# A change to a kernel

A Trainium2 kernel in Tile. Each change is traced through the code before it is run; then its result is given, and at the end why.

## The inputs

From the reference program:

~~~python
D_MODEL = 1024
BATCH = 1
SEQ = 1024
DEPTH = 1
DEC_BATCH = 8
DEC_SEQ = 1
PAST_LEN = 8192
PAGE_SIZE = 128
D_MIX = D_MODEL
D_GDN = D_MIX // 2
D_SGU = D_MIX - D_GDN
GDN_HEADS = 4
GDN_DK = D_GDN // GDN_HEADS
GDN_DV = D_GDN // GDN_HEADS
GDN_CHUNK = 64
CONV_W = 4
D_QKV = 3 * D_GDN
SGU_HEADS = 4
SGU_DH = D_SGU // SGU_HEADS
SGU_CHUNK = 128
D_FF = 4 * D_MODEL
D_PLE = 256
D_IN = D_QKV + D_GDN + 2 * GDN_HEADS + 2 * D_SGU
EPS = 1e-6
kernel_name = 'hybrid_gdn_chunkmlp_decode_step'
_first_inputs = setup_inputs
_narrow_inputs = setup_inputs
~~~

The reference program's inputs, by name, type and shape:

~~~text
x_prompt: float32 [1, 1024, 1024]
x_sample: float32 [8, 1, 1024]
state_conv: float32 [1, 8, 3, 1536]
state_gdn: float32 [1, 8, 4, 128, 128]
p_prompt: float32 [1, 1, 1024, 256]
p_sample: float32 [1, 8, 1, 256]
g_mix: float32 [1, 1024]
w_in: float32 [1, 1024, 3080]
w_conv: float32 [1, 4, 1536]
a_log: float32 [1, 4]
dt_bias: float32 [1, 4]
gdn_norm: float32 [1, 128]
sgu_ln_g: float32 [1, 512]
sgu_ln_b: float32 [1, 512]
w_s: float32 [1, 4, 128, 128]
b_s: float32 [1, 4, 128]
w_out: float32 [1, 1024, 1024]
g_ff: float32 [1, 1024]
w_up: float32 [1, 1024, 4096]
w_down: float32 [1, 4096, 1024]
g_ple: float32 [1, 1024]
w_ple: float32 [1, 256, 1024]
w_ple_gate: float32 [1, 1024, 1024]
g_final: float32 [1024]
~~~

## The kernel

This version passes the check below. Parts that the changes do not touch are left out, as marked.

~~~python
from contextlib import ExitStack
from itertools import islice
import concourse.bass as bass
import concourse.tile as tile
from concourse import mybir
from concourse._compat import with_exitstack
from concourse.masks import make_identity
F32 = mybir.dt.float32
F32R = mybir.dt.float32r
I32 = mybir.dt.int32
AF = mybir.ActivationFunctionType
ALU = mybir.AluOpType
PSUM = bass.MemoryType.PSUM
DRAM = bass.MemoryType.DRAM
P = 128
T = 1024
TS = 8
NT = T + TS
D = 1024
KD = D // P
NH = 4
NU = T // P
DPLE = 256
EPS = 1e-6
PRI = 1000
# ... lines 26 to 40 stand in the diff
CONV = 10
KK = 15.02
MRG = 2.32
INV = 49.38
RB_W = 10.0
ROW0 = 2.5
ROW = 2.5
FIN0 = 5.0
# ... lines 49 to 51 left out
LATE = 1
# ... lines 53 to 106 left out
):
    nc = tc.nc
    V, S, G, PE, SY = nc.vector, nc.scalar, nc.gpsimd, nc.tensor, nc.sync
    def pool(name, bufs=1, space=None, side=None):
        kw = {} if space is None else {"space": space}
        if side is not None:
            kw["side"] = side
        if space is not DRAM:
            kw["reuse_waits"] = "tile"
        return tc.tile_pool(name=name, bufs=bufs, **kw)
    cst = ctx.enter_context(pool("cst", side="right"))
    wst = ctx.enter_context(pool("wst", 1, side="right"))
    wsp = ctx.enter_context(pool("wsp", RING, side="right"))
    dram = ctx.enter_context(pool("dram", 1, DRAM))
    slx = ctx.enter_context(ExitStack())
# ... lines 122 to 124 left out
    ident = cst.tile([P, P], F32, name="ident")
    make_identity(nc, ident)
    ones = cst.tile([P, P], F32, name="ones")
    G.memset(ones, 1.0)
    def f32(ap):
        return ap.bitcast(F32)
    def split(dst_hi, dst_lo, src, hi_eng, lo_eng):
        if hi_eng is S:
            S.copy(dst_hi, src)
# ... lines 134 to 139 stand in the diff
    def form(src, hi_eng=S, lo_eng=V):
        hi = wsp.tile([P, 512], F32R, tag="whi", name="whi").rearrange("p (a b) -> p a b", a=4)
        lo = wsp.tile([P, 512], F32R, tag="wlo", name="wlo").rearrange("p (a b) -> p a b", a=4)
        if len(src.shape) == 4:
            a = src.shape[1]
            split(hi.rearrange("p (a c) b -> p a c b", a=a), lo.rearrange("p (a c) b -> p a c b", a=a), src, hi_eng, lo_eng)
        else:
            split(hi, lo, src, hi_eng, lo_eng)
        return hi, lo
    def load_w(src, lo_eng=V, prio=PRI, by_m=False):
        st = wst.tile([P, 1024], F32, tag="st", name="st")
        with tc.high_priority(prio):
            if by_m:
# ... lines 153 to 155 left out
                parts = [v[:, :, j, :] for j in range(2)]
            else:
                v = st.rearrange("p (a b) -> p a b", a=8)
                SY.dma_start(v, src)
                parts = [v[:, 4 * j : 4 * j + 4, :] for j in range(2)]
            return [form(x, lo_eng=lo_eng) for x in parts]
    def by_k(w, j):
        return [w[k // 4][j][:, k % 4, :] for k in range(KD)]
    gps = [None]
    def gemm_steps(whi, wlo, xs, evac, blocks=range(NB), sizes=BLK):
        nk = len(whi)
        for n in blocks:
            o, w = sizes[n]
            ps = gps[0].tile([P, BW], F32, tag="g", name="g")
            for k in range(nk):
                xh, xl = xs[k][0][:, o : o + w], xs[k][1][:, o : o + w]
                PE.matmul(ps[:, :w], lhsT=whi[k], rhs=xh, start=(k == 0), stop=False)
                PE.matmul(ps[:, :w], lhsT=wlo[k], rhs=xh, start=False, stop=False)
                PE.matmul(ps[:, :w], lhsT=whi[k], rhs=xl, start=False, stop=(k == nk - 1))
                if k == nk - 1:
                    with tc.high_priority(PRI):
                        evac(ps, n, o, w)
                yield 3 * w * 0.000425
    clock = [0.0]
    tasks = []
    def spawn(gen, delay=0.0):
        tasks.append([clock[0] + delay, gen])
# ... lines 183 to 189 left out
    def weave(main):
        for cost in main:
            clock[0] += cost
            wake()
# ... lines 194 to 208 left out
    def rsqrt_act(pl, out, a, tag):
# ... lines 210 to 214 left out
        V.scalar_tensor_tensor(t, in0=r, scalar=-0.5, in1=a, op0=ALU.mult, op1=ALU.mult)
        V.tensor_mul(t, t, r)
        V.scalar_tensor_tensor(out, in0=t, scalar=1.5, in1=r, op0=ALU.add, op1=ALU.mult)
    xfm_d = dram.tile([KD, P, NT], F32, name="xfm_d")
    row_d = dram.tile([16, 1152], F32, name="row_d")
    gc_d = dram.tile([NH, T], F32, name="gc_d")
    rb_d = dram.tile([NH, T], F32, name="rb_d")
    inv_d = dram.tile([2, NH, 4, NU, 32, 32], F32, name="inv_d")
    ck_d = dram.tile([NH, NU, P, 5, P], F32, name="ck_d")
# ... lines 224 to 230 stand in the diff
        ra1 = mix.enter_context(pool("ra1"))
        sr = mix.enter_context(pool("sr"))
        RA = [(ra1 if i < 8 else ra2).tile([P, NT], F32R, name=f"ra{i}") for i in range(16)]
        mc = mix.enter_context(pool("mc"))
        sm = mix.enter_context(pool("sm", 2))
        def pst(name, shape=(P, 512), tag="pp", bufs=PP):
            return pss.tile(list(shape), F32, tag=tag, bufs=bufs, name=name)
# ... lines 238 to 241 left out
        xt = []
        def load_x(c):
            tg, nb = (("kt", 1), ("vt", 1), ("dt", 1), ("va", 1), ("at", 2), ("at", 2), ("sf", 2), ("sf", 2), ("kp", 1))[c]
            t = sr.tile([P, NT], F32, tag=tg, bufs=nb, name="xt")[:, :D]
# ... lines 246 to 265 left out
        ps = prx.tile([P, 81], F32, tag="rB", bufs=1, name="vT")
        PE.transpose(ps, vrow, ident[:81, :81])
        V.tensor_copy(vec, ps)
        gmix, gff, gple, gfin = (vec[:, 8 * i : 8 * i + 8] for i in range(4))
# ... lines 270 to 272 left out
        G.affine_select(triu, ones, pattern=[[1, P]], compare_op=ALU.is_ge, fill=0.0, base=0, channel_multiplier=-1)
# ... lines 274 to 322 left out
        xs = [(RA[2 * k], RA[2 * k + 1]) for k in range(KD)]
# ... lines 324 to 326 left out
        pss = mix.enter_context(pool("pss", 1, PSUM))
# ... lines 328 to 423 left out
            def evac(ps, n, o, w):
                S.copy(pre[:, 3 + o : 3 + o + w], ps[:, :w])
# ... lines 426 to 446 left out
        gated = []
# ... lines 448 to 457 left out
            ssf = sm.tile([P, 2 * NU], F32, tag="ss", name="ssf")
# ... lines 459 to 490 left out
            at = sr.tile([P, T], F32, tag="at", bufs=2, name="at")
# ... lines 492 to 628 left out
                s2 = tn.tile([P, P], F32, tag="st", bufs=2, name="st")
# ... lines 630 to 647 left out
            f = sm.tile([P, NU], F32, tag="of", bufs=4, name="of")
# ... lines 649 to 654 left out
        def gdn_out(h, z):
# ... lines 656 to 660 left out
            for u0 in (0, 4):
                cs = slice(u0 * P, u0 * P + 512)
                o = tn.tile([P, 512], F32, tag="sq", bufs=2, name="oh")
                SY.dma_start(o, or_d[h, :, cs])
                with tc.high_priority(PRI):
                    V.tensor_mul(v3(o), v3(o), f[:, u0 : u0 + 4, None].to_broadcast([P, 4, P]))
                yield OUTW
                ps = transposes(o, 0, "oT")
                V.scalar_tensor_tensor(z[:, cs], in0=ps, scalar=gdnn, in1=z[:, cs], op0=ALU.mult, op1=ALU.mult)
                yield 1.0
# ... lines 671 to 678 stand in the diff
            at = yield from gdn_gates(h, kq)
            sf = yield from gdn_inverse(h, at)
            while len(scanned) < h or "values" not in gs[h]:
                yield 0.5
            yield from gdn_scan(h, gs[h], sf)
            scanned.append(h)
        def values(h, vf):
# ... lines 686 to 706 left out
            def evac(ps, n, o, w):
                S.activation(t[:, o : o + w], ps[:, :w], func)
# ... lines 709 to 809 left out
                vc = tn.tile([P, NH, P], F32, tag="sq", bufs=2, name="vc")
# ... lines 811 to 839 left out
            wsn = sr.tile([P, NT], F32, tag="at", bufs=2, name="wsn")[:, :512].rearrange("p (h s) -> p h s", h=NH)
# ... lines 841 to 868 left out
        us = []
# ... lines 870 to 889 left out
                    z = sr.tile([P, NT], F32, tag="at", bufs=2, name="z")
                yield from unit_to(z, AF.Silu)
                spawn(gdn_out(h, z), GO)
        with tc.manual_schedule(engines={mybir.EngineType.PE}):
# ... lines 894 to 896 left out
            for r4 in range(0, 32, 8):
                ub = sr.tile([P, 8, P], F32, tag="va", name="ub")
                SY.dma_start(ub, us_d[r4 : r4 + 8, :].partition_broadcast(P))
                sv3 = load_s0(r4 // TS)
                G.tensor_mul(sv3, sv3, egf[:, r4 : r4 + 8, None].to_broadcast([P, 8, P]))
                G.tensor_mul(ub, ub, kq_s[:, r4 : r4 + 8, 0:1].to_broadcast([P, 8, P]))
                G.tensor_add(sv3, sv3, ub)
# ... lines 904 to 917 stand in the diff
            out_plan = [out_src(half, m) for half in range(2) for m in range(4)]
            wq_out = [load_w(out_plan.pop(0), by_m=True)]
            def out_half(half, done):
                xs = [(RA[8 * half + 2 * k], RA[8 * half + 2 * k + 1]) for k in range(4)]
                sizes = QBLK if half else BLK
                for m in range(4):
                    ws = wq_out.pop(0)
# ... lines 925 to 932 left out
                    if half == 0:
                        for j in range(2):
                            yield from steps(j, range(NB))
                    else:
                        for tp in range(2):
                            for j in range(2):
                                yield from steps(j, (2 * tp, 2 * tp + 1))
                            done(m, tp)
# ... lines 941 to 966 stand in the diff
        weaving.__enter__()
# ... lines 968 to 1003 stand in the diff
            with tc.high_priority(PRI):
                ra = wst.tile([P, 2, 4, P], F32, tag="st", name="ra")
                rb = [tp.tile([P, 4, P], F32, tag="rb", bufs=4, name="rb") for _ in range(2)]
                a11, a22, a21, a12 = ra[:, 0], ra[:, 1], *rb
                for a, u, half in ((a11, 0, 0), (a22, 1, 1), (a21, 1, 0), (a12, 0, 1)):
                    SY.dma_start(a, up_quarter(2 * p + u, half))
            yield form(a11)
# ... lines 1011 to 1014 left out
            s2 = tp.tile([P, 4, P], F32, tag="sb", bufs=1, name="s2")
# ... lines 1016 to 1020 left out
            yield form(a12)
            s4 = tp.tile([P, 4, P], F32, tag="sa", bufs=1, name="s4")
            G.tensor_sub(s4, a12, s2)
            yield form(s4)
    def up_stage():
        source = up_forms()
        forms = [next(source) for _ in range(RING)]
        for p in range(16):
# ... lines 1029 to 1101 stand in the diff
    with tc.manual_schedule(engines={mybir.EngineType.PE}):
        spawn(up_rows())
# ... lines 1104 to 1231 stand in the diff
        y = y_prompt[0, c * P : (c + 1) * P, :] if c < NU else y_sample[:, 0, :]
        if a == 0:
            S.activation(yo[:r, 0:512], ps[:r], AF.Copy, scale=tok[:r, c : c + 1])
# ... lines 1235 to 1277 stand in the diff
                y_out(c, a, yt(c, a, pss, "s2"), tok, yo)
                yield YT
    gated = []
# ... lines 1281 to 1300 stand in the diff
                yo = wst.tile([P, D], F32, tag="st", name="yo")
            for a in range(2):
                y_out(c, a, yts[c, a], tok, yo)
_INS = [
    "x_prompt", "x_sample", "state_conv", "state_gdn", "p_prompt", "p_sample", "g_mix", "w_in", "w_conv", "a_log",
    "dt_bias", "gdn_norm", "sgu_ln_g", "sgu_ln_b", "w_s", "b_s", "w_out", "g_ff", "w_up", "w_down", "g_ple", "w_ple",
    "w_ple_gate", "g_final",
# ... lines 1308 to 1311 left out
def kernel(**inputs):
# ... lines 1313 to 1318 left out
    for name in _INS:
        a = _np.ascontiguousarray(inputs[name])
        arrays[f"in_{name}"] = a
        args.append(nc.dram_tensor(f"in_{name}", a.shape, mybir.dt.from_np(a.dtype), kind="ExternalInput").ap())
    for i, shape in enumerate(_OUTS):
        args.append(nc.dram_tensor(f"out_{i}", shape, F32, kind="ExternalOutput").ap())
# ... lines 1325 to 1328 left out
~~~

## The check

Each version is built for the chip and then run in the instruction-level simulator with its race detector on. The run must end, and the outputs must be finite and agree with the reference within bounds. A version can fail by a data race, a semaphore race, a deadlock, NaN or inf, wrong values, a read of memory that it has not written, or a refusal by the build. The simulator fills memory that was never written with NaN and refuses most reads of bytes that still belong to an earlier tile. Tile gives a tile its slot at its first write; tiles of one tag take their slots in the order in which the code first writes them, while other ready work may be reordered; a deadlock over slots is found when the kernel is built.

## Change 1, to the kernel above

~~~diff
--- before.py
+++ after.py
@@ -26,15 +26,15 @@
 BLK = [(0, 384), (384, 384), (768, 264)]
 BW = 384
 NB = len(BLK)
-HB = NT // 4
-QBLK = [(i * HB, HB) for i in range(4)]
-STEPS = (("P1", 0, "A", True), ("P4", 6, "C", True), ("P5", 3, "D", True), ("P6", 5, "A", False),
-         ("P7", 4, "B", True), ("P2", 2, "A", True), ("P3", 1, "D", False))
-FREE = [x[1] for x in STEPS]
+WT = (256, 260)
+QBLK = [(0, 256), (256, 256), (512, 260), (772, 260)]
+TOFF = (0, 256)
+STEPS = (("P1", "A", True), ("P4", "C", True), ("P5", "D", True), ("P6", "A", False),
+         ("P7", "B", True), ("P2", "A", True), ("P3", "D", False))
 TURN0 = [(0, 0), (1, 0), (0, 1), (2, 0), (1, 1), (2, 1)] + [(i, t) for i in range(3, 7) for t in range(2)]
 TURN = [(i, t) for i in range(7) for t in range(2)]
 RING = 4
-DBLK = (2, 2, 4, 4, 4, 4, 4, 4, 4)
+DSTEPS = (("P1", 0), ("P5", 4), ("P6", 5), ("P7", 6), ("P4", 3), ("P2", 1), ("P3", 2))
 PP = 3
 XF = 6
 HOP = 1.34
@@ -134,6 +134,14 @@
         else:
             hi_eng.tensor_copy(dst_hi, src)
         lo_eng.tensor_sub(dst_lo, src, f32(dst_hi))
+    def permuted(dst, src, o, w):
+        c = min(o + w, 768)
+        out = [(dst[:, o:c], src[:, o:c])] if o < c else []
+        if o + w > 768:
+            out.append((dst[:, 772:1028], src[:, 768:1024]))
+            out.append((dst[:, 512:1032].rearrange("p (a b) -> p a b", a=2)[:, :, 256:260],
+                        src[:, T:NT].rearrange("p (a b) -> p a b", a=2)))
+        return out
     def split_gain(dst, src, gain):
         S.activation(dst[0], src, AF.Copy, scale=gain)
         V.scalar_tensor_tensor(dst[1], in0=src, scalar=gain, in1=f32(dst[0]), op0=ALU.mult, op1=ALU.subtract)
@@ -224,7 +232,8 @@
     us_d = dram.tile([32, P], F32, name="us_d")
     or_d = dram.tile([NH, P, T], F32, name="or_d")
     vs_d = dram.tile([NH, P, NT], F32, name="vs_d")
-    h_d = dram.tile([32, P, 2, NT], F32, name="h_d")
+    f_d = dram.tile([4, 7, P, 8 * 258], F32, name="f_d")
+    x1_d = dram.tile([KD, P, NT], F32, name="x1_d")
     psx = ctx.enter_context(ExitStack())
     gps[0] = psx.enter_context(pool("psg", 6 - PP, PSUM))
     with ExitStack() as mix:
@@ -671,8 +680,8 @@
             while not x_used:
                 yield 0.5
             for o, w in BLK:
-                b = slice(o, o + w)
-                split(RA[8 + 2 * h][:, b], RA[9 + 2 * h][:, b], z[:, b], S, V)
+                for (hi, src), (lo, _) in zip(permuted(RA[8 + 2 * h], z, o, w), permuted(RA[9 + 2 * h], z, o, w)):
+                    split(hi, lo, src, S, V)
         def chain(h, kq):
             while not gated:
                 yield 0.5
@@ -904,14 +913,16 @@
                 SY.dma_start(gdn_sample[0, :, r4 // TS].rearrange("t k v -> k t v"), sv3)
             for o, w in BLK:
                 for h in range(NH):
-                    split(RA[2 * h][:, o : o + w], RA[2 * h + 1][:, o : o + w], us[h][:, o : o + w], S, V)
+                    for (hi, src), (lo, _) in zip(permuted(RA[2 * h], us[h], o, w), permuted(RA[2 * h + 1], us[h], o, w)):
+                        split(hi, lo, src, S, V)
             X1 = [sl.tile([P, NT], F32, tag="pre", bufs=2, name="x1") for _ in range(2)]
             for _ in range(2):
                 xk = sl.tile([P, 2, NT], F32, tag="kq", bufs=2, name="x1")
                 X1 += [xk[:, 0, :], xk[:, 1, :]]
             X1 += [sl.tile([P, NT], F32, tag="fo", bufs=2, name="x1") for _ in range(2)]
             for m in range(KD):
-                SY.dma_start(X1[m], xfm_d[m])
+                for dst, src in permuted(X1[m], xfm_d[m], 0, NT):
+                    SY.dma_start(dst, src)
             def out_src(half, m):
                 r0 = 512 * (1 - half)
                 return w_out[0, r0 : r0 + 512, :].rearrange("(k p) (j m c) -> m p k j c", p=P, j=2, c=P)[m]
@@ -941,26 +952,29 @@
             weave(out_half(0, None))
             drain()
         mix.close()
-        fst = ctx.enter_context(pool("fst"))
-        FB = fst.tile([P, 14, 8 * HB], F32R, name="fb")
-        Q = fst.tile([P, 8, HB], F32, name="q8")
+        fx = ExitStack()
+        fst = fx.enter_context(pool("fst"))
+        FB = [(fst.tile([P, 4, 4128], F32R, name="fb"), 3), (fst.tile([P, 3, 4128], F32R, name="fa"), 0)]
+        qst = fx.enter_context(pool("qst"))
+        Q = qst.tile([P, 8 * 260], F32, name="q8")
         def xform(k, tp):
-            H2 = HB // 2
-            cells = FB[:, 7 * tp : 7 * tp + 7, :]
+            w = WT[tp]
+            h2 = w // 2
             for s in range(2):
-                q = Q[:, 4 * s : 4 * s + 4, :].rearrange("p a (b c) -> p (a b) c", b=2)
+                q = Q[:, 1040 * s : 1040 * s + 8 * h2].rearrange("p (a b) -> p a b", a=8)
                 with tc.high_priority(2 * PRI):
-                    for i in range(2):
-                        x = X1[k + 4 * i][:, 2 * HB * tp : 2 * HB * tp + 2 * HB].rearrange("p (a b) -> p a b", a=2)
-                        S.activation(q[:, 2 * i : 2 * i + 2], x[:, :, H2 * s : H2 * s + H2],
-                                     AF.Copy, scale=gff[:, k + 4 * i : k + 4 * i + 1])
-                    G.tensor_sub(q[:, 4:6], q[:, 0:1].to_broadcast([P, 2, H2]), q[:, 1:3])
-                    G.tensor_sub(q[:, 6], q[:, 2], q[:, 4])
-                    G.tensor_sub(q[:, 7], q[:, 3], q[:, 6])
-                    hi = cells[:, :, HB * k + H2 * s : HB * k + H2 * s + H2]
-                    lo = cells[:, :, HB * (k + 4) + H2 * s : HB * (k + 4) + H2 * s + H2]
-                    S.copy(hi, q[:, 1:8])
-                    V.tensor_sub(lo, q[:, 1:8], f32(hi))
+                    for i, slots in ((0, q[:, 0:8:7]), (1, q[:, 5:7])):
+                        x = X1[k + 4 * i][:, 512 * tp : 512 * tp + 2 * w].rearrange("p (a b) -> p a b", a=2)
+                        S.activation(slots, x[:, :, h2 * s : h2 * s + h2], AF.Copy, scale=gff[:, k + 4 * i : k + 4 * i + 1])
+                    G.tensor_sub(q[:, 2:5:2], q[:, 7:8].to_broadcast([P, 2, h2]), q[:, 0:7:6])
+                    G.tensor_sub(q[:, 3], q[:, 6], q[:, 2])
+                    G.tensor_sub(q[:, 1], q[:, 5], q[:, 3])
+                    c0 = 2048 * tp + w * k + h2 * s
+                    for fb, i0 in FB[::-1]:
+                        hi, lo = fb[:, :, c0 : c0 + h2], fb[:, :, c0 + 4 * w : c0 + 4 * w + h2]
+                        qi = q[:, i0 : i0 + fb.shape[1]]
+                        S.copy(hi, qi)
+                        V.tensor_sub(lo, qi, f32(hi))
         def up_quarter(u, half):
             return w_up[0, 512 * half : 512 * half + 512, u * P : u * P + P].rearrange("(k p) m -> p k m", p=P)
         weaving = tc.manual_schedule(engines={mybir.EngineType.PE, mybir.EngineType.Pool})
@@ -968,36 +982,44 @@
         weave(out_half(1, xform))
     ra2x.close()
     psx.close()
-    x1p = ctx.enter_context(pool("x1p", side="right"))
-    rr = x1p.tile([P, NT], F32, name="rr")
-    def tok_stat(ss, power, chunks=range(NU + 1), more=None):
+    def chunk(v, c):
+        return v[:, :, 512:516] if c == NU else v[:, c // 2 % 2, TOFF[c // 4] + c % 2 * P : TOFF[c // 4] + c % 2 * P + P]
+    def tok_sums(ps, ss, chunks, more=None):
+        for c in chunks:
+            r = P if c < NU else TS
+            v = chunk(ss, c)
+            if c == NU:
+                s8 = tp.tile([P, 2, 4], F32, tag="s8", bufs=1, name="s8")
+                V.tensor_copy(s8, v)
+                v = s8.rearrange("p a b -> p (a b)")
+            PE.matmul(ps[:r, c : c + 1], lhsT=v, rhs=ones[:, 0:1], start=True, stop=not more)
+            if more:
+                PE.matmul(ps[:r, c : c + 1], lhsT=more[c], rhs=ones[:, 0:1], start=False, stop=True)
+    def tok_mean(tok, ps, chunks):
+        for c0 in sorted({c // 2 * 2 for c in chunks if c < NU}):
+            V.tensor_scalar(tok[:, c0 : c0 + 2], ps[:, c0 : c0 + 2], 1.0 / D, EPS, op0=ALU.mult, op1=ALU.add)
+        if NU in chunks:
+            V.tensor_scalar(tok[:TS, 8:9], ps[:TS, 8:9], 1.0 / D, EPS, op0=ALU.mult, op1=ALU.add)
+    def tok_stat(ss, chunks=range(NU + 1), more=None):
         ps = pss.tile([P, 16], F32, tag="s2", name="ms")
         tok = tp.tile([P, 9], F32, tag="tok", bufs=2, name="tok")
         V.memset(tok, 1.0)
-        for c in chunks:
-            r = P if c < NU else TS
-            PE.matmul(ps[:r, c : c + 1], lhsT=ss[:, c * P : c * P + r], rhs=ones[:, 0:1], start=True, stop=not more)
-            if more:
-                d = (c - more[1]) * P
-                PE.matmul(ps[:r, c : c + 1], lhsT=more[0][:, d : d + r], rhs=ones[:, 0:1], start=False, stop=True)
-        tok_power(tok, ps, power, chunks, more)
+        tok_sums(ps, ss, chunks, more)
+        tok_mean(tok, ps, chunks)
+        (rsqrt_act if more else rsqrt)(tp, tok[:, :], tok[:, :], "rp")
         return tok
-    def tok_power(tok, ps, power, chunks, fast=None):
-        c0, c1 = chunks[0], min(chunks[-1] + 1, NU)
-        V.tensor_scalar(tok[:, c0:c1], ps[:, c0:c1], 1.0 / D, EPS, op0=ALU.mult, op1=ALU.add)
-        if chunks[-1] == NU:
-            V.tensor_scalar(tok[:TS, 8:9], ps[:TS, 8:9], 1.0 / D, EPS, op0=ALU.mult, op1=ALU.add)
-        if power != 1:
-            (rsqrt_act if fast else rsqrt)(tp, tok[:, :], tok[:, :], "rp")
-    def row_stat(tok, out, i, ps):
+    def row_put(tok, i, ps):
         PE.transpose(ps[:9, :], tok, ident)
         row = tp.tile([9, P], F32, tag="row", bufs=1, name="row")
         V.tensor_copy(row, ps[:9, :])
         SY.dma_start(row_d[i : i + 1, :].rearrange("o (a b) -> (o a) b", a=9), row)
-        SY.dma_start(out, row_d[i, :NT].partition_broadcast(P))
+    def row_get(out, i):
+        for t in range(2):
+            SY.dma_start(out[:, :, TOFF[t] : TOFF[t] + 256],
+                         row_d[i, 512 * t : 512 * t + 512].rearrange("(a b) -> a b", a=2).partition_broadcast(P))
+        SY.dma_start(out[:, :, 512:516], row_d[i, T:NT].rearrange("(a b) -> a b", a=2).partition_broadcast(P))
     ust = ExitStack()
     tp = ust.enter_context(pool("ut", 2, side="right"))
-    th = ust.enter_context(pool("th", 2, side="right"))
     pu = ust.enter_context(pool("pu", 1, PSUM))
     def up_forms():
         for p in range(16):
@@ -1029,73 +1051,86 @@
             bank, u1, u2, u3 = {}, {}, {}, {}
             turn = TURN if p else TURN0
             for n, (i, t) in enumerate(turn):
-                name, f, b, first = STEPS[i]
+                name, b, first = STEPS[i]
                 wh, wl = forms[7 * p + i]
+                w = WT[t]
                 if first:
-                    bank[b, t] = pu.tile([P, 512], F32, tag=f"{b}{t}", name=b)[:, :HB]
+                    bank[b, t] = pu.tile([P, 512], F32, tag=f"{b}{t}", name=b)[:, :w]
                 ps = bank[b, t]
-                x = FB[:, 7 * t + f, :].rearrange("p (j k c) -> p j k c", j=2, c=HB)
+                fb, i0 = FB[i < 3]
+                x = fb[:, i - i0, 2048 * t : 2048 * t + 8 * w].rearrange("p (j k c) -> p j k c", j=2, c=w)
                 for k in range(4):
                     for j, (a, c) in enumerate(((wh, 0), (wl, 0), (wh, 1))):
                         PE.matmul(ps, lhsT=a[:, k, :], rhs=x[:, c, k, :], start=(first and k == 0 and j == 0),
                                   stop=(k == 3 and j == 2), skip_group_check=True)
                     if k < 3:
-                        yield 3 * HB * 0.000455
+                        yield 3 * w * 0.000455
                 if (i, t) not in turn[n + 1 :] and (i, 1 - t) not in turn[n + 1 :]:
-                    forms += [w for w in (next(source, None),) if w]
-                q = Q[:, 4 * t : 4 * t + 4, :]
+                    forms += [f for f in (next(source, None),) if f]
+                q = Q[:, 1024 * t : 1024 * t + 4 * w].rearrange("p (a b) -> p a b", a=4)
                 with tc.high_priority(PRI):
                     if name == "P1":
-                        u1[t] = tp.tile([P, HB], F32, tag="u1", name="u1")
+                        u1[t] = tp.tile([P, 260], F32, tag="u1", name="u1")[:, :w]
                         S.copy(u1[t], ps)
                     elif name == "P6":
-                        u2[t] = tp.tile([P, HB], F32, tag="u2", name="u2")
+                        u2[t] = tp.tile([P, 260], F32, tag="u2", name="u2")[:, :w]
                         S.copy(u2[t], ps)
                     elif name == "P7":
-                        u3[t] = tp.tile([P, HB], F32, tag="u3", name="u3")
+                        u3[t] = tp.tile([P, 260], F32, tag="u3", name="u3")[:, :w]
                         V.tensor_add(u3[t], u2[t], ps)
                         V.tensor_add(q[:, 2], u3[t], bank["D", t])
-                        V.tensor_add(q[:, 3], u3[t], bank["C", t])
+                        V.tensor_add(q[:, 1], u3[t], bank["C", t])
                     elif name == "P2":
-                        V.tensor_add(q[:, 1], u1[t], ps)
+                        V.tensor_add(q[:, 0], u1[t], ps)
                     elif name == "P3":
-                        V.tensor_add(q[:, 0], u2[t], ps)
-                if name == "P7":
-                    hidden(2 * p + 1, t, q[:, 2:4])
-                elif name == "P3":
-                    hidden(2 * p, t, q[:, 0:2])
-                yield 3 * HB * 0.000455
-    def hidden(u, t, q):
-        S.activation(q, q, AF.Relu)
-        hs = th.tile([P, 2, 2 * HB], F32R, tag="hs", name="hs")
-        v = hs.rearrange("p j (a b) -> p j a b", a=2)
-        S.activation(v[:, 0], q, AF.Square)
-        G.tensor_mul(q, q, q)
-        V.tensor_sub(v[:, 1], q, f32(v[:, 0]))
-        SY.dma_start(h_d[u, :, :, 2 * HB * t : 2 * HB * t + 2 * HB], f32(hs))
+                        V.tensor_add(q[:, 3], u2[t], ps)
+                if name in ("P7", "P3"):
+                    for func in (AF.Relu, AF.Square):
+                        v = q[:, 1:3] if name == "P7" else q[:, 0:4:3]
+                        S.activation(v, v, func)
+                if name == "P3":
+                    dforms(p, t, q)
+                yield 3 * w * 0.000455
+    def dforms(p, t, q):
+        w = WT[t]
+        tt = tp.tile([P, 4 * 260], F32, tag="tt", name="tt")[:, : 4 * w].rearrange("p (a b) -> p a b", a=4)
+        G.tensor_sub(tt[:, 1:4:2], q[:, 3:4].to_broadcast([P, 2, w]), q[:, 0:3:2])
+        G.tensor_sub(tt[:, 2], q[:, 2], tt[:, 1])
+        G.tensor_sub(tt[:, 0], q[:, 1], tt[:, 2])
+        c0 = 1024 * t + w * (p % 4)
+        SY.dma_start(f_d[p // 4, 0:3, :, c0 : c0 + w].rearrange("f p c -> p f c"), q[:, 0:3])
+        SY.dma_start(f_d[p // 4, 3:7, :, c0 : c0 + w].rearrange("f p c -> p f c"), tt)
     def up_rows():
         tok = tp.tile([P, 9], F32, tag="tok", bufs=2, name="tok")
         V.memset(tok, 1.0)
-        for o, w in ((0, 256), (256, 256), (512, 256), (768, 264)):
-            ss = tp.tile([P, 264], F32, tag="sq0", bufs=1, name="ssu")
-            S.activation(ss[:, :w], X1[0][:, o : o + w], AF.Square)
+        for m in range(KD):
+            SY.dma_start(x1_d[m], X1[m])
+            yield 3.0
+        for t in range(2):
+            w = 2 * WT[t]
+            b = slice(512 * t, 512 * t + w)
+            ss = tp.tile([P, 520], F32, tag="sq0", bufs=1, name="ssu")
+            S.activation(ss[:, :w], X1[0][:, b], AF.Square)
             for m in range(1, KD):
-                q = tp.tile([P, 264], F32, tag="sq1", bufs=1, name="qu")
-                S.activation(q[:, :w], X1[m][:, o : o + w], AF.Square)
+                q = tp.tile([P, 520], F32, tag="sq1", bufs=1, name="qu")
+                S.activation(q[:, :w], X1[m][:, b], AF.Square)
                 G.tensor_add(ss[:, :w], ss[:, :w], q[:, :w])
                 yield 5.0
             yield 5.0
             ps = pu.tile([P, 512], F32, tag="B0", name="ms")
-            chunks = range(o // P, (o + w + P - 1) // P)
-            for c in chunks:
-                r = P if c < NU else TS
-                PE.matmul(ps[:r, c : c + 1], lhsT=ss[:, c * P - o : c * P - o + r], rhs=ones[:, 0:1], start=True, stop=True)
+            v = ss[:, :w].rearrange("p (a b) -> p a b", a=2)
+            for c in range(4 * t, 4 * t + 4):
+                PE.matmul(ps[:, c : c + 1], lhsT=v[:, c // 2 % 2, c % 2 * P : c % 2 * P + P], rhs=ones[:, 0:1], start=True, stop=True)
+            if t:
+                s8 = tp.tile([P, 2, 4], F32, tag="s8", bufs=1, name="s8")
+                V.tensor_copy(s8, v[:, :, 256:260])
+                PE.matmul(ps[:TS, 8:9], lhsT=s8.rearrange("p a b -> p (a b)"), rhs=ones[:, 0:1], start=True, stop=True)
             with tc.high_priority(PRI):
-                tok_power(tok, ps, 1, chunks)
+                tok_mean(tok, ps, range(4 * t, 4 * t + 4 + t))
             yield 5.0
         V.reciprocal(tok, tok)
         yield ROW
-        row_stat(tok, rr, 1, pu.tile([P, 512], F32, tag="B0", name="msT")[:, :P])
+        row_put(tok, 1, pu.tile([P, 512], F32, tag="B0", name="msT")[:, :P])
     up = up_stage()
     weave(islice(up, 4 * len(TURN0)))
     weaving.__exit__(None, None, None)
@@ -1104,128 +1139,244 @@
         weave(up)
         drain()
     ust.close()
+    fx.close()
+    slx.close()
+    pacc = ctx.enter_context(pool("pacc", side="right"))
+    ACC = pacc.tile([P, 2, 2, 4, 516], F32, name="acc")
+    ss = pacc.tile([P, 2, 516], F32, name="ss")
+    sq = pacc.tile([P, 516], F32, name="sq")
+    dx = ExitStack()
+    dst = dx.enter_context(pool("dst", side="right"))
+    dac = dx.enter_context(pool("dac", side="right"))
+    psd = dx.enter_context(pool("psd", 8, PSUM))
+    acc = {"P1": ACC[:, 0, 0], "P6": ACC[:, 0, 1], "P7": ACC[:, 1, 0], "P5": ACC[:, 1, 1]}
+    for name in ("P4", "P2", "P3"):
+        acc[name] = dac.tile([P, 4, 516], F32, name=f"acc_{name}")
+    xst = ctx.enter_context(pool("xst"))
+    XS = {(ab, 0): [xst.tile([P, 4, 516], F32R, name=f"xs{ab}{i}") for i in range(2)] for ab in range(2)}
+    rr = xst.tile([P, 2, 516], F32, name="rr")
+    dlx = ExitStack()
+    dl = dlx.enter_context(pool("dl"))
+    HC = [None, [dl.tile([P, 2064], F32R, name=f"h1{i}") for i in range(2)]]
+    AC = {"A12": dl.tile([P, 2064], F32, name="a12")}
+    dl.tile([P, 1032], F32, name="gap")
+    for name in ("A22", "A21"):
+        AC[name] = dl.tile([P, 2064], F32, name=name.lower())
+    HC[0] = [dl.tile([P, 2064], F32R, name=f"h0{i}") for i in range(2)]
+    AC["A11"] = dl.tile([P, 2064], F32, name="a11")
+    raw = dl.tile([P, 2064], F32, name="raw")
+    seq = [(j, i) for j in range(4) for i in range(7)]
+    def load_raw(n):
+        if n < len(seq):
+            j, i = seq[n]
+            SY.dma_start(raw, f_d[j, DSTEPS[i][1]])
+    def split_raw(n):
+        if n < len(seq):
+            hi, lo = HC[n % 2]
+            with tc.high_priority(PRI):
+                for c in (slice(0, 1024), slice(1024, 2064)):
+                    S.copy(hi[:, c], raw[:, c])
+                    V.tensor_sub(lo[:, c], raw[:, c], f32(hi[:, c]))
+    def load_a(j, name):
+        s, half = int(name[2]) - 1, int(name[1]) - 1
+        src = w_down[0, 1024 * j : 1024 * j + 1024, :].rearrange("(k s p) m -> s p k m", s=2, p=P)[s]
+        with tc.high_priority(PRI):
+            SY.dma_start(AC[name][:, :2048].rearrange("p (k m) -> p k m", k=4), src[:, :, half * 512 : half * 512 + 512])
+    def a_of(name, p):
+        return AC[name][:, :2048].rearrange("p (k m) -> p k m", k=4)[:, :, p * P : p * P + P]
+    def down_forms():
+        for j in range(4):
+            sums = dst.tile([P, 4, 4, P], F32, tag="s", name="sums")
+            for name, _ in DSTEPS:
+                for p in range(4):
+                    with tc.high_priority(PRI):
+                        if name == "P5":
+                            G.tensor_add(sums[:, p], a_of("A21", p), a_of("A22", p))
+                        elif name == "P6":
+                            G.tensor_sub(sums[:, p], sums[:, p], a_of("A11", p))
+                        if name in ("P7", "P3"):
+                            f = dst.tile([P, 4, P], F32, tag="t", name="sd")
+                            G.tensor_sub(f, *((a_of("A21", p), a_of("A11", p)) if name == "P7" else (a_of("A12", p), sums[:, p])))
+                        else:
+                            f = {"P1": "A11", "P4": "A22", "P2": "A12"}.get(name)
+                            f = a_of(f, p) if f else sums[:, p]
+                        f = form(f)
+                    yield f
+    def x1_old(name, ab, nn):
+        v = AC[name].rearrange("p (a b) -> p a b", a=4)
+        for t in range(2):
+            SY.dma_start(v[:, :, TOFF[t] : TOFF[t] + WT[t]],
+                         x1_d[4 * ab : 4 * ab + 4, :, 512 * t + nn * WT[t] : 512 * t + (nn + 1) * WT[t]].rearrange("m p c -> p m c"))
+        return v
+    begun = set()
+    def finish(ab, nn, p, xo):
+        a = ACC[:, ab, nn, p]
+        V.tensor_mul(a, a, rr[:, nn])
+        G.tensor_add(a, a, xo[:, p])
+        if nn in begun:
+            S.activation(sq, a, AF.Square)
+            G.tensor_add(ss[:, nn], ss[:, nn], sq)
+        else:
+            begun.add(nn)
+            S.activation(ss[:, nn], a, AF.Square)
+    def gate_in(ab, nn, p):
+        m = p + 4 * ab
+        hi, lo = XS[ab, nn]
+        split_gain((hi[:, p], lo[:, p]), ACC[:, ab, nn, p], gple[:, m : m + 1])
+    def down():
+        load_raw(0)
+        load_a(0, "A11")
+        split_raw(0)
+        load_raw(1)
+        load_a(0, "A21")
+        load_a(0, "A22")
+        load_a(0, "A12")
+        row_get(rr, 1)
+        source = down_forms()
+        forms = [next(source) for _ in range(RING)]
+        xo = {}
+        for n, (j, i) in enumerate(seq):
+            name = DSTEPS[i][0]
+            split_raw(n + 1)
+            load_raw(n + 2)
+            hs = HC[n % 2]
+            end = j == 3
+            for p in range(4):
+                wh, wl = forms.pop(0)
+                for t in range(2):
+                    w = WT[t]
+                    ps = psd.tile([P, 512], F32, tag="d", name="d")[:, :w]
+                    xh, xl = (h[:, 1024 * t : 1024 * t + 4 * w].rearrange("p (k c) -> p k c", k=4) for h in hs)
+                    for k in range(4):
+                        PE.matmul(ps, lhsT=wh[:, k, :], rhs=xh[:, k, :], start=(k == 0), stop=False)
+                        PE.matmul(ps, lhsT=wl[:, k, :], rhs=xh[:, k, :], start=False, stop=False)
+                        PE.matmul(ps, lhsT=wh[:, k, :], rhs=xl[:, k, :], start=False, stop=(k == 3))
+                    to = {"P2": "P1", "P3": "P6"}.get(name, name) if end else name
+                    a = acc[to][:, p, TOFF[t] : TOFF[t] + w]
+                    with tc.high_priority(PRI):
+                        if j == 0:
+                            S.copy(a, ps)
+                        else:
+                            V.tensor_add(a, a, ps)
+                f = next(source, None)
+                if f:
+                    forms.append(f)
+                if end:
+                    def add(eng, x, y):
+                        eng.tensor_add(acc[x][:, p], acc[x][:, p], acc[y][:, p])
+                    if name == "P6":
+                        add(G, "P6", "P1")
+                        add(G, "P1", "P2")
+                    elif name == "P7":
+                        add(G, "P7", "P6")
+                        add(G, "P6", "P5")
+                        add(V, "P5", "P7")
+                        add(G, "P6", "P3")
+                    elif name == "P4":
+                        add(V, "P7", "P4")
+                        finish(1, 1, p, xo[1, 1])
+                    elif name == "P2":
+                        finish(1, 0, p, xo[1, 0])
+                        gate_in(1, 0, p)
+                    elif name == "P3":
+                        finish(0, 0, p, xo[0, 0])
+                        gate_in(0, 0, p)
+                yield 24 * 258 * 0.000455
+            if not end:
+                for name in {3: ("A11", "A21"), 4: ("A22",), 6: ("A12",)}.get(i, ()):
+                    load_a(j + 1, name)
+            elif i == 3:
+                xo[1, 1] = x1_old("A11", 1, 1)
+                xo[1, 0] = x1_old("A21", 1, 0)
+            elif i == 4:
+                xo[0, 0] = x1_old("A22", 0, 0)
+            elif i == 5:
+                xo[0, 1] = x1_old("A11", 0, 1)
+        for p in range(4):
+            finish(0, 1, p, xo[0, 1])
+    with tc.manual_schedule(engines={mybir.EngineType.PE, mybir.EngineType.SP}):
+        weave(down())
+    dx.close()
+    dlx.close()
+    gst = ctx.enter_context(pool("gst"))
+    XS.update({(ab, 1): [gst.tile([P, 4, 516], F32R, name=f"xt{ab}{i}") for i in range(2)] for ab in range(2)})
+    for p in range(4):
+        for ab in range(2):
+            gate_in(ab, 1, p)
     tp = ctx.enter_context(pool("tp", 3, side="right"))
     wst2 = ctx.enter_context(pool("wst2", side="right"))
-    ss = wst2.tile([P, NT], F32, name="ss")
     ty = ctx.enter_context(pool("ty", 1, side="right"))
     gps[0] = ctx.enter_context(pool("psg2", 4, PSUM))
     pss = ctx.enter_context(pool("pss2", 4, PSUM))
-    cells = [FB[:, 7 * t + f, :] for f in FREE for t in range(2)]
-    def cell(i):
-        v = cells[i].rearrange("p (j c) -> p j c", j=2)
-        return v[:, 0, :], v[:, 1, :]
-    def dn_src(u, n, i):
-        w = 1024 // n
-        return w_down[0, u * P : (u + n) * P, i * w : (i + 1) * w].rearrange("(k p) m -> p k m", p=P)
-    def gate_src(m):
-        return w_ple_gate[0, :, m * P : m * P + P].rearrange("(k p) m -> p k m", p=P)
-    U0 = [sum(DBLK[:i]) for i in range(len(DBLK))]
-    plan = [(dn_src(u, n, i), n) for u, n in zip(U0, DBLK) for i in range(n)] + [(gate_src(m), 8) for m in range(KD)] * 2
+    plan = [w_ple_gate[0, :, m * P : m * P + P].rearrange("(k p) m -> p k m", p=P) for m in range(KD)] * 2
     staged, ready = [], []
     def stage():
         n = len(staged)
         if n < len(plan):
-            src, a = plan[n]
-            st = (wst2 if n % 2 else wst).tile([P, 1024], F32, tag="st", name="st")
+            st = (wst2 if n % 2 else wst).tile([P, 8, P], F32, tag="st", name="st")
             with tc.high_priority(PRI):
-                SY.dma_start(st.rearrange("p (a b) -> p a b", a=a), src)
-            v = st.rearrange("p (a c b) -> p a c b", a=a, b=P)
-            if a == 8:
-                parts = [v[:, 4 * j : 4 * j + 4, 0, :] for j in range(2)]
-            else:
-                parts = [v[:, :, 4 * j // a : 4 * (j + 1) // a, :] for j in range(2)]
-            staged.append(parts)
+                SY.dma_start(st, plan[n])
+            staged.append(st)
     def halves():
         n = len(ready)
         if n < len(plan):
             with tc.high_priority(PRI):
-                ready.append([form(x) for x in staged[n]])
+                ready.append([form(staged[n][:, 4 * j : 4 * j + 4, :]) for j in range(2)])
+    stage()
+    stage()
+    halves()
     cur = [0]
     def next_w():
         halves()
         stage()
         cur[0] += 1
         return ready[cur[0] - 1]
-    def add_ss(m, b):
-        if m == 0:
-            S.activation(ss[:, b], X1[m][:, b], AF.Square)
-        else:
-            q = tp.tile([P, BW], F32, tag="q", name="q")
-            w = b.stop - b.start
-            S.activation(q[:, :w], X1[m][:, b], AF.Square)
-            G.tensor_add(ss[:, b], ss[:, b], q[:, :w])
-    xs = [cell((m + 8) % 12) for m in range(KD)]
-    HC = [cell(u % 12) for u in range(32)]
-    def load_h(u):
-        if u < 32:
-            SY.dma_start(f32(cells[u % 12]).rearrange("p (j c) -> p j c", j=2), h_d[u])
-    def down():
-        loaded = DBLK[0]
-        for u in range(loaded):
-            load_h(u)
-        for u0, nk in zip(U0, DBLK):
-            hs = HC[u0 : u0 + nk]
-            last = u0 + nk == 32
-            per = 4 // nk
-            for i in range(nk):
-                ws = next_w()
-                while loaded < u0 + nk + 4 * (i + 1) // nk:
-                    load_h(loaded)
-                    loaded += 1
-                for m in range(i * 2 * per, (i + 1) * 2 * per):
-                    wh, wl = ws[m // per % 2]
-                    def evd(ps, n, o, w):
-                        t = tp.tile([P, BW], F32, tag="t", name="t")
-                        V.tensor_mul(t[:, :w], ps[:, :w], rr[:, o : o + w])
-                        xv = X1[m][:, o : o + w]
-                        (V if last else G).tensor_add(xv, xv, t[:, :w])
-                        if last:
-                            split_gain((xs[m][0][:, o : o + w], xs[m][1][:, o : o + w]), xv, gple[:, m : m + 1])
-                            add_ss(m, slice(o, o + w))
-                    yield from gemm_steps([wh[:, k * per + m % per, :] for k in range(nk)],
-                                          [wl[:, k * per + m % per, :] for k in range(nk)], hs, evd)
-    with tc.manual_schedule(engines={mybir.EngineType.PE, mybir.EngineType.SP}):
-        stage()
-        stage()
-        halves()
-        weave(down())
-    wpl = [[half[:, :D] for half in cell(12 + k)] for k in range(2)]
+    wpl = [[gst.tile([P, D], F32R, name=f"wpl{k}{i}") for i in range(2)] for k in range(2)]
     for k in range(2):
         st = ty.tile([P, D], F32, tag="yo", bufs=2, name="st")
         SY.dma_start(st, w_ple[0, k * P : (k + 1) * P, :])
-        split(wpl[k][0], wpl[k][1], st[:, :], S, V)
-    pp = [cell(4 + k) for k in range(2)]
+        split(wpl[k][0][:, :], wpl[k][1][:, :], st[:, :], S, V)
+    pp = [[gst.tile([P, 2, 516], F32R, name=f"pp{k}{i}") for i in range(2)] for k in range(2)]
     pt = []
     for c0 in (0, 4, 8):
         t = ty.tile([P, 4, DPLE], F32, tag="yo", bufs=2, name="pt") if c0 < NU else ty.tile([TS, 1, DPLE], F32, tag="pt", bufs=1, name="pt")
         SY.dma_start(t, p_prompt[0, 0, c0 * P : c0 * P + 512, :].rearrange("(c p) d -> p c d", p=P) if c0 < NU else p_sample[0])
         pt += [t[:, c, :] for c in range(t.shape[1])]
     def p_in():
-        for n, (o, w) in enumerate(BLK):
+        for c in (0, 4, NU, 2, 6):
             for k in range(2):
                 ps = pss.tile([P, 512], F32, tag="s2", name="pT")
-                for c in range(o // P, (o + w + P - 1) // P):
-                    r = P if c < NU else TS
-                    PE.transpose(ps[:, c * P - o : c * P - o + r], pt[c][:, k * P : (k + 1) * P], ident[:r, :r])
-                S.copy(pp[k][0][:, o : o + w], ps[:, :w])
-                V.tensor_sub(pp[k][1][:, o : o + w], ps[:, :w], f32(pp[k][0][:, o : o + w]))
+                if c == NU:
+                    PE.transpose(ps[:, :TS], pt[c][:, k * P : (k + 1) * P], ident[:TS, :TS])
+                    dst = [chunk(h, c) for h in pp[k]]
+                    v = ps[:, :TS].rearrange("p (a b) -> p a b", a=2)
+                else:
+                    for a in range(2):
+                        PE.transpose(ps[:, a * P : a * P + P], pt[c + a][:, k * P : (k + 1) * P], ident)
+                    dst = [h[:, c // 2 % 2, TOFF[c // 4] : TOFF[c // 4] + 256] for h in pp[k]]
+                    v = ps[:, :256]
+                S.copy(dst[0], v)
+                V.tensor_sub(dst[1], v, f32(dst[0]))
                 yield PT
+    def blk(v, n):
+        return v[:, n % 2, TOFF[n // 2] : TOFF[n // 2] + WT[n // 2]]
+    def x_of(m, n):
+        return ACC[:, m // 4, n % 2, m % 4, TOFF[n // 2] : TOFF[n // 2] + WT[n // 2]]
     def emb(m, n):
-        o, w = BLK[n]
         c = slice(m * P, m * P + P)
-        ps = pss.tile([P, BW], F32, tag="s2", name="em")
+        ps = pss.tile([P, 512], F32, tag="s2", name="em")[:, : WT[n // 2]]
         for k in range(2):
-            (wh, wl), (xh, xl) = wpl[k], pp[k]
-            xh, xl = xh[:, o : o + w], xl[:, o : o + w]
-            PE.matmul(ps[:, :w], lhsT=wh[:, c], rhs=xh, start=(k == 0), stop=False)
-            PE.matmul(ps[:, :w], lhsT=wl[:, c], rhs=xh, start=False, stop=False)
-            PE.matmul(ps[:, :w], lhsT=wh[:, c], rhs=xl, start=False, stop=(k == 1))
+            wh, wl = wpl[k]
+            xh, xl = (blk(h, n) for h in pp[k])
+            PE.matmul(ps, lhsT=wh[:, c], rhs=xh, start=(k == 0), stop=False)
+            PE.matmul(ps, lhsT=wl[:, c], rhs=xh, start=False, stop=False)
+            PE.matmul(ps, lhsT=wh[:, c], rhs=xl, start=False, stop=(k == 1))
         return ps
     def yt(c, a, pl, tag):
         r = P if c < NU else TS
         ps = pl.tile([P, 512], F32, tag=tag, name="yT")
         for j in range(4):
-            PE.transpose(ps[:r, j * P : j * P + P], X1[a * 4 + j][:, c * P : c * P + r], ident)
+            PE.transpose(ps[:r, j * P : j * P + P], x8[:, a, j] if c == NU else chunk(ACC[:, a, :, j], c), ident)
         return ps
     def y_out(c, a, ps, tok, yo):
         r = P if c < NU else TS
@@ -1235,43 +1386,59 @@
         else:
             V.tensor_scalar_mul(yo[:r, 512:], ps[:r], tok[:r, c : c + 1])
         SY.dma_start(y[:, a * 512 : a * 512 + 512], yo[:r, a * 512 : a * 512 + 512])
-    def gate_units(blocks, last, q7):
+    def gate_units(blocks, q7=None):
         for m in range(KD):
-            def evg(ps, n, o, w, m=m):
-                b = slice(o, o + w)
-                t = tp.tile([P, BW], F32, tag="t", name="t")
-                V.tensor_mul(t[:, :w], ps[:, :w], rr[:, b])
-                S.activation(t[:, :w], t[:, :w], AF.Sigmoid)
-                V.tensor_mul(t[:, :w], t[:, :w], emb(m, n)[:, :w])
-                xv = X1[m][:, b]
-                (V if last else G).tensor_add(xv, xv, t[:, :w])
-                if last and m == KD - 1:
-                    q7.append(tp.tile([P, BW], F32, tag="q", name="q"))
-                    S.activation(q7[0][:, :w], xv, AF.Square)
+            def evg(ps, n, m=m):
+                w = WT[n // 2]
+                t = tp.tile([P, 260], F32, tag="t", name="t")[:, :w]
+                V.tensor_mul(t, ps, blk(rr, n))
+                S.activation(t, t, AF.Sigmoid)
+                V.tensor_mul(t, t, emb(m, n))
+                xv = x_of(m, n)
+                (V if q7 else G).tensor_add(xv, xv, t)
+                if q7 and m == KD - 1:
+                    S.activation(q7[0][:, n // 2, :w], xv, AF.Square)
                     V.tensor_scalar_mul(xv, xv, gfin[:, m : m + 1])
                 else:
-                    add_ss(m, b)
+                    if m == 0:
+                        S.activation(blk(ss, n), xv, AF.Square)
+                    else:
+                        q = tp.tile([P, 260], F32, tag="q", name="q")[:, :w]
+                        S.activation(q, xv, AF.Square)
+                        G.tensor_add(blk(ss, n), blk(ss, n), q)
                     S.activation(xv, xv, AF.Copy, scale=gfin[:, m : m + 1])
-            def evac(*a, evg=evg):
-                if rowed:
-                    evg(*a)
-                else:
-                    held.append(lambda: evg(*a))
-            w = next_w()
-            yield from gemm_steps(by_k(w, 0), by_k(w, 1), xs, evac, blocks)
+            ws = next_w()
+            for n in blocks:
+                w = WT[n // 2]
+                ps = gps[0].tile([P, 512], F32, tag="g", name="g")[:, :w]
+                for k in range(KD):
+                    wh, wl = (h[:, k % 4, :] for h in ws[k // 4])
+                    xh, xl = (h[:, k % 4, TOFF[n // 2] : TOFF[n // 2] + w] for h in XS[k // 4, n % 2])
+                    PE.matmul(ps, lhsT=wh, rhs=xh, start=(k == 0), stop=False)
+                    PE.matmul(ps, lhsT=wl, rhs=xh, start=False, stop=False)
+                    PE.matmul(ps, lhsT=wh, rhs=xl, start=False, stop=(k == KD - 1))
+                    if k == KD - 1:
+                        with tc.high_priority(PRI):
+                            if rowed:
+                                evg(ps, n)
+                            else:
+                                held.append(lambda ps=ps, n=n, evg=evg: evg(ps, n))
+                    yield 3 * w * 0.000455
     held, rowed = [], []
     def rows():
-        tok = tok_stat(ss, -0.5)
+        tok = tok_stat(ss)
         yield ROW
-        row_stat(tok, rr, 2, pss.tile([P, P], F32, tag="s2", name="msT"))
+        row_put(tok, 2, pss.tile([P, P], F32, tag="s2", name="msT"))
+        row_get(rr, 2)
         rowed.append(1)
         for ev in held:
             ev()
-    def first_out(c1):
-        tok = tok_stat(ss, -0.5, range(c1))
+    first, second = (0, 1, 4, 5), (2, 3, 6, 7, NU)
+    def first_out():
+        tok = tok_stat(ss, first)
         yield FIN
-        for c in range(c1):
-            while c >= c1 - LATE and not gated:
+        for c in first:
+            while c == first[-1] and not gated:
                 yield 0.5
             yo = ty.tile([P, D], F32, tag="yo", bufs=2, name="yo")
             for a in range(2):
@@ -1281,20 +1448,29 @@
     with tc.manual_schedule(engines={mybir.EngineType.PE}):
         spawn(p_in(), PT)
         spawn(rows(), ROW0)
-        weave(gate_units((0, 1), False, None))
-        c0 = BLK[2][0] // P
-        spawn(first_out(c0), FIN0)
-        q7 = []
-        weave(gate_units((2,), True, q7))
+        weave(gate_units((0, 2)))
+        spawn(first_out(), FIN0)
+        q7 = tp.tile([P, 2, 260], F32, tag="q7", bufs=1, name="q7")
+        q8 = tp.tile([P, 2, 4], F32, tag="q8", bufs=1, name="q8")
+        V.memset(q8, 0.0)
+        weave(gate_units((1, 3), [q7]))
         gated.append(1)
+        V.tensor_copy(q8[:, 1, :], q7[:, 1, 256:260])
+        more = {c: q7[:, c // 4, c % 2 * P : c % 2 * P + P] for c in second[:4]}
+        more[NU] = q8.rearrange("p a b -> p (a b)")
+        x8 = tp.tile([P, 2, 4, 8], F32, tag="x8", bufs=1, name="x8")
+        for a in range(2):
+            V.tensor_copy(x8[:, a].rearrange("p j (n b) -> p n j b", n=2), ACC[:, a, :, :, 512:516])
         yts = {}
         drain()
-        for c in range(c0, NU + 1):
-            yts[c, 0] = yt(c, 0, gps[0], "g")
-        tok = tok_stat(ss, -0.5, range(c0, NU + 1), (q7[0], c0))
-        for c in range(c0, NU + 1):
+        for c in second:
+            if len(yts) < 4:
+                yts[c, 0] = yt(c, 0, gps[0], "g")
+        tok = tok_stat(ss, second, more)
+        for n, c in enumerate(second):
+            if (c, 0) not in yts:
+                yts[c, 0] = yt(c, 0, gps[0], "g")
             yts[c, 1] = yt(c, 1, pss, "s2")
-        for c in range(c0, NU + 1):
             if c < NU:
                 yo = ty.tile([P, D], F32, tag="yo", bufs=2, name="yo")
             else:
~~~

### Trace

1. The diff in order.
- Constants: `QBLK` becomes 256/256/260/260, `STEPS` loses its index, and `DSTEPS` is new.
- `permuted` moves the sample columns; the RA splits and X1 loads use it.
- `h_d` becomes `f_d` and `x1_d`.
- `FB` becomes fb (4 cells) and fa (3), with Q at 2080 columns. `xform` is re-slotted.
- Statistics are rewritten as `chunk`, `tok_sums`, `tok_mean`, `row_put` and `row_get`. `rr` moves.
- The up stage gets new q slots. `dforms` replaces `hidden`, and `up_rows` gets two blocks.
- The down stage is now Winograd, with ACC, AC, HC, raw and psd (8 banks).
- The gate and output phase is rewritten over `[P, 2, 516]` layouts.

2. `permuted`, all of 0..1032: dst 0:768 takes src 0:768, and 772:1028 takes 768:1024. The 260-wide pair view, columns 256:260, is 768:772 and 1028:1032, from 1024:1032. That is 768+256+8 = 1032. Blocks (0,384), (384,384) and (768,264) partition the same set, so every column of X1 and RA is written once.

3. `xform`, tp=1, s=1: w=260 and h2=130, so q is Q[1040:2080], exactly the end. Slots are 0=B11, 7=B12, 5=B21, 6=B22. Then q2=B12−B11, q4=B12−B22, q3=B22−q2 and q1=B21−q3. fa holds q0..2 (P1,P4,P5) and fb holds q3..6 (P6,P7,P2,P3). `FB[i < 3]` picks fa for i=0..2, matching. The last lo end is 2048+260·3+130+1040+130 = 4128, inside the cell.

4. Up outputs: A holds P1 then P1+P6, and D holds P5 then P5+P3. q0=P1+P2=C11, q1=U3+P4=C21, q2=U3+P5=C22 and q3=U2+P5+P3=C12. Relu and Square run on slots 1,2 after P7 and on 0,3 after P3, so each slot once. All four are written before `dforms`.

5. `dforms`: f_d slots 0..2 are B11, B21, B22. Slots 3..6 are B21−T2, T1=B12−B11, T2=B22−T1 and B12−B22. `DSTEPS` reads P1:0, P5:4, P6:5, P7:6, P4:3, P2:1, P3:2, which agrees. Columns 1024t+w(p%4) end at 1024 and 2064, so raw finds all 2064 written. w_down rows 1024j+256k+128s match u=8j+2k+s.

6. Bank B0: can the `up_rows` matmul land inside P7 of t=0? PE is in code order, so a new B0 tile there would wait for an evacuation behind it. One p costs 7·(1.39776+1.4196)=19.72. The dangerous wakes are at 11.62, 11.97 and 12.32 of a period. If a task's time accumulates exactly, B0 is asked for at 64, 109 and 116.5, remainders 4.8, 10.4 and 17.9. If it rounds up at each wake it is about 68, 115.5 and 123.6, remainders 8.8, 16.9 and 5.3. The wake code is left out, but both usual forms miss the window.

7. Down algebra at j=3. After P6: acc P6 becomes U2, and P1 gains old P2. After P7: P7 becomes U3, P6 gains P5, P5 gains U3 (C22), and P6 gains old P3. P4 completes C21. The last P2 goes to P1 and the last P3 to P6. The P7 weight form is A21−A11 against B12−B22, signs agreeing. `finish(1,1)`, `(1,0)`, `(0,0)`, `(0,1)` each follow their final addition. `begun` makes the first use of each ss half a write.

8. Down buffers. Forms run 4 ahead, one whole step. A11 and A21 are last read by P7 forms, emitted during i=2; their reload follows i=3. A22 is last read during i=3 and reloaded after i=4. A12 is last read during i=5 and reloaded after i=6. For j=3, `xo[1,1]` in A11 is used at i=4 before the `(0,1)` load after i=5. HC[(n+1)%2] was last read at step n−1. Does the single `sums` slot deadlock? Its last reader (P3, p=3) is emitted at i=5, and the next write comes at the next j's P5 forms, later. No cycle appears.

9. Space in the down phase, bytes per partition: pacc 33024+4128+2080=39232, dst 10240, dac 24768, xst 37152, dl 78432, wst and wsp 20480. The sum is 210304, plus cst. The Trainium skill's SBUF page puts usable space near 208 KiB, 212992. The passing up phase already held at least FB and Q 123840, X1 33024, weights 20480, rr 4128 and temporaries 29632, which is 211104 plus cst. So cst is at most 1888, and the new total is at most 212192, which fits. The new up phase totals about 209184 plus cst, less than before. psd takes 8 banks after pu is closed.

10. `slx.close()`: X1 is read by `up_rows` and copied to x1_d first, and nothing later uses X1. Whether `vec` or `ident` sits there: `ident` and `ones` are in cst; the allocation of `vec` is left out.

11. Statistics. Chunk c maps to n=c//2%2, t=c//4; the sample tail 512:516 is gathered in s8 as 8 columns. `tok_mean` on (2,3,6,7,8) reads columns 2:4, 6:8 and 8, all written. `more[c]` takes q7[c//4], and q8 is zero then the n=1 samples; the n=0 samples already include m=7 in ss. x8 reorders `[P,2,4,4]` legally and is filled before the transposes.

12. Does `emb` read pp before `p_in` fills it? Block 0 needs the two c=0 steps. Block 2 needs six steps (0, 4, NU). The block 2 evacuation is emitted at 8·0.349+7·0.355=5.28, so six PT must fit within it, about 0.8 each. In the old code four had to fit in about 7.4. PT is left out. One step is two 128-column transposes, so a small value is plausible. This is the tightest point, and the printed lines do not break it.

13. Gate weights: `ready` holds two pairs, four slots of whi; the next pair's slot was read by matmuls already emitted. Held evacuations are released near 5, with at most two of four g tiles waiting. At the end, four `g` tiles are taken and the fifth comes after c=2's output. No slot cycle appears.

14. Forecast: algebra, column maps, slots and space close. The riskiest new access is `emb(m, 2)` on pp columns 512:516; `for c in (0, 4, NU, 2, 6)` writes them early, subject to PT. The hidden home of `vec` and the B0 timing are lesser risks. A pass is the more likely result, with an unwritten read or a slot deadlock next.

Verdict before the run: it passes the check (chance of passing: 71 in 100).

### Result

The version passed the check. It also gave the right result on a Trainium2 chip.

## Why change 1 passed

A near version deadlocked:

~~~text
DeadlockException: Deadlock detected!
Tile st_15109 (needed by I-15110, InstDMACopy from kernel.py::1318) is waiting for a slot of tag 'st' (without tag= or offset=, a tile's tag is its name) of pool 'wst' (bufs=1); all of that tag's slots are held by st_15065.
Tile h0_11060 (needed by I-11068, InstTensorTensor from kernel.py::1179) is waiting for a slot of tag 'h0' (without tag= or offset=, a tile's tag is its name) of pool 'dl' (bufs=1); all of that tag's slots are held by h0_11059.
If the tiles on a line above must be live at the same time, raise bufs= for their tag or give some of them another tag.
[cut]
~~~

From that version to this one:

~~~diff
--- before.py
+++ after.py
@@ -1154,14 +1154,14 @@
         acc[name] = dac.tile([P, 4, 516], F32, name=f"acc_{name}")
     xst = ctx.enter_context(pool("xst"))
-    XS = {(ab, 0): [xst.tile([P, 4, 516], F32R, name="xs") for _ in range(2)] for ab in range(2)}
+    XS = {(ab, 0): [xst.tile([P, 4, 516], F32R, name=f"xs{ab}{i}") for i in range(2)] for ab in range(2)}
     rr = xst.tile([P, 2, 516], F32, name="rr")
     dlx = ExitStack()
     dl = dlx.enter_context(pool("dl"))
-    HC = [None, [dl.tile([P, 2064], F32R, name="h1") for _ in range(2)]]
+    HC = [None, [dl.tile([P, 2064], F32R, name=f"h1{i}") for i in range(2)]]
     AC = {"A12": dl.tile([P, 2064], F32, name="a12")}
     dl.tile([P, 1032], F32, name="gap")
     for name in ("A22", "A21"):
         AC[name] = dl.tile([P, 2064], F32, name=name.lower())
-    HC[0] = [dl.tile([P, 2064], F32R, name="h0") for _ in range(2)]
+    HC[0] = [dl.tile([P, 2064], F32R, name=f"h0{i}") for i in range(2)]
     AC["A11"] = dl.tile([P, 2064], F32, name="a11")
     raw = dl.tile([P, 2064], F32, name="raw")
@@ -1300,5 +1300,5 @@
     dlx.close()
     gst = ctx.enter_context(pool("gst"))
-    XS.update({(ab, 1): [gst.tile([P, 4, 516], F32R, name="xs") for _ in range(2)] for ab in range(2)})
+    XS.update({(ab, 1): [gst.tile([P, 4, 516], F32R, name=f"xt{ab}{i}") for i in range(2)] for ab in range(2)})
     for p in range(4):
         for ab in range(2):
@@ -1332,10 +1332,10 @@
         cur[0] += 1
         return ready[cur[0] - 1]
-    wpl = [[gst.tile([P, D], F32R, name="wpl") for _ in range(2)] for k in range(2)]
+    wpl = [[gst.tile([P, D], F32R, name=f"wpl{k}{i}") for i in range(2)] for k in range(2)]
     for k in range(2):
         st = ty.tile([P, D], F32, tag="yo", bufs=2, name="st")
         SY.dma_start(st, w_ple[0, k * P : (k + 1) * P, :])
         split(wpl[k][0][:, :], wpl[k][1][:, :], st[:, :], S, V)
-    pp = [[gst.tile([P, 2, 516], F32R, name="pp") for _ in range(2)] for k in range(2)]
+    pp = [[gst.tile([P, 2, 516], F32R, name=f"pp{k}{i}") for i in range(2)] for k in range(2)]
     pt = []
     for c0 in (0, 4, 8):
~~~

The easiest place to break was the naming of tiles that live together in `bufs=1` pools. The message states the deciding rule: "without tag= or offset=, a tile's tag is its name". `HC[0]` is a hi and lo pair. `split_raw` writes hi, then `V.tensor_sub(lo[:, c], raw[:, c], f32(hi[:, c]))`, and the `down()` matmuls read both, again at later even steps. Hi therefore cannot be released before lo is written.

In the near version both were `name="h0"` in pool `dl`. `h0_11060`, needed by the InstTensorTensor I-11068 (the lo subtraction), waited for the slot that `h0_11059` held. That closes a cycle over one slot. The `st` line of the message is likely a follow-on, since later weight staging depends on the stuck down stage. The message's cut part may hold more.

Here `name=f"h0{i}"` gives h00 and h01, hence two tags and two slots. The same edit separates `h1`, the four `xs` tiles of pool `xst`, the `xs` tiles of `gst`, and `wpl` and `pp`. Those shared the fault in the near version by the same rule, but the printed part of the message names none of them (not run). The near version ended in the build, so nothing reached a chip.

The other risks close in the code: Winograd signs, column maps, and operand reloads one step behind the last form.

The trace in hindsight. The forecast was right, on algebra (steps 3 to 5, 7), reload timing (step 8) and bytes (step 9); these recount correctly. No step asked whether tiles live together share a tag. Steps 8 and 13 sought slot cycles only in reused slots, and step 9 counted each tile as having its own slot without citing its name.

Two figures in step 12 are off. "about 0.8 each" is 5.28/6 = 0.88. "about 7.4" is 15 · 3 · 384 · 0.000425 = 7.34.

Steps 6 (wake code), 10 (home of `vec`) and 12 (`PT`) rested on left-out lines. The pass shows that none of them broke this build and simulation. The chip run gave the right result as well.

To carry over. When a change allocates tiles in comprehensions or loops inside a `bufs=1` pool, list each tile's tag (its name if no tag= or offset= is given) and check that tiles which must be live together do not share one, unless `bufs=` for that tag is raised to hold them all.
